# A change to a kernel

A Trainium2 kernel in raw Bass. Each change is traced through the code before it is run; then its result is given, and at the end why.

## The inputs

From the reference program:

~~~python
D_MODEL = 1024
BATCH = 1
SEQ = 256
DEPTH = 2
CHUNK = 64
N_META = 16
N_PAD = CHUNK - N_META
N_MIXERS = 2
RMS_EPS = 1e-6
L2_EPS = 1e-6
GDN_QK_HEADS = 8
GDN_V_HEADS = 16
GDN_HEAD_DIM = 128
GDN_CONV = 4
GDN_KEY_DIM = GDN_QK_HEADS * GDN_HEAD_DIM
GDN_VAL_DIM = GDN_V_HEADS * GDN_HEAD_DIM
GDN_QKV_DIM = 2 * GDN_KEY_DIM + GDN_VAL_DIM
GDN_IN = GDN_QKV_DIM + GDN_VAL_DIM + 2 * GDN_V_HEADS
ML_HEADS = 4
ML_QK_DIM = 128
ML_V_DIM = 256
ML_GATE_CAP = 15.0
ML_QK_TOT = ML_HEADS * ML_QK_DIM
ML_V_TOT = ML_HEADS * ML_V_DIM
ML_IN = 2 * ML_QK_TOT + 2 * ML_V_TOT + 2 * ML_HEADS
FFN_DIM = 2816
FFN_CONV = 3
N_GDN_LAYERS = (DEPTH + 1) // 2
N_ML_LAYERS = DEPTH // 2
CONV_WIDTH = 512
CONV_K = 3
SWA_HEADS = 8
SWA_KV_HEADS = 2
SWA_HEAD_DIM = 64
WINDOW = 128
SWA_BLOCK = 128
GLA_HEADS = 4
GLA_DK = 64
GLA_DV = 128
GLA_GATE_RANK = 16
GLA_GATE_TAU = 16.0
GLA_CHUNK = 64
MLA_HEADS = 4
MLA_Q_RANK = 256
MLA_KV_RANK = 128
MLA_NOPE = 64
MLA_ROPE = 32
MLA_V = 128
MLA_BLOCK = 128
def setup_inputs(seed=0):
    out = dict(first_inputs(seed))
    for name, value in second_inputs(seed + 1).items():
        if name != "x":
            out[name + "_2"] = value
    return out
def setup_inputs(seed=0):
    import zlib
    import numpy as np
    out = dict(_drawn_inputs(seed))
    spreads = {}
    factors = {'ev_sinks_2': 8.0,
     'od_gla_w_gate_2': 3.784,
     'od_gla_b_gate_2': 8.0,
     'od_gla_norm_g_2': 8.0,
     'od_mla_q_norm_g_2': 8.0,
     'od_mla_kv_norm_g_2': 8.0}
    for name, (base, spread) in spreads.items():
        noise = np.random.default_rng([zlib.crc32(name.encode()), seed]).standard_normal(out[name].shape)
        drawn = base * np.exp(spread * noise) if base else spread * noise
        out[name] = __import__('jax').numpy.asarray(drawn.astype(out[name].dtype))
    for name, factor in factors.items():
        out[name] = (out[name] * factor).astype(out[name].dtype)
    return out
~~~

## The kernel

This version passes the check below. Parts that the changes do not touch are left out, as marked.

~~~python
from contextlib import ExitStack
import numpy as np
import concourse.bass as bass
from concourse import mybir
from concourse.alu_op_type import AluOpType as ALU
F32 = mybir.dt.float32
F32R = mybir.dt.float32r
ACT = mybir.ActivationFunctionType
AX = mybir.AxisListType.X
P = 128
D = 1024
KC = D // P
N_META, SEQ = 16, 256
T1 = N_META + SEQ
T2 = SEQ
# ... lines 16 to 36 left out
WORK = 6720
SLOTS = 4
AHEAD = 3
BLOCK = 8 * P
class Steps:
    def __init__(self, sem, table, key):
        self.sem, self.seen = sem, 0
# ... lines 44 to 46 left out
    def mark(self, name):
        self.seen += 1
        base, turns = self.loop or (0, 1)
        self.table[name] = (base, self.seen, turns)
        return self.sem, 1
    def repeat(self, turns):
        return _Repeat(self, turns)
    def at(self, name, i=None):
        if not self.counted and name not in self.table:
            return self.sem, 1
        base, seen, turns = self.table[name]
        per_turn = self.table.get(("per turn", base), 0)
        if i is None:
            return self.sem, base + (turns - 1) * per_turn + seen
        return self.sem, i * per_turn + (base + seen)
# ... lines 62 to 67 left out
        s.loop, s.seen = (self.base, self.turns), 0
# ... lines 69 to 72 left out
        s.seen, s.loop = self.base + self.turns * s.seen, None
# ... lines 74 to 96 left out
PHASES = [("gdn_in", "tiles", 48), ("gdn_out", "wide", 16), ("up0", "tiles", 44), ("down0", "wide", 22),
          ("ml_in", "tiles", 25), ("ml_out", "wide", 8), ("up1", "tiles", 44), ("down1", "wide", 22),
          ("ev_in", "tiles", 18), ("ev_out", "wide", 8), ("up2", "tiles", 44), ("down2", "wide", 22),
          ("od_in", "tiles", 17), ("od_out", "wide", 8), ("up3", "tiles", 44), ("down3", "wide", 22)]
FIRST_BLOCK, _n = {}, 0
for _name, _kind, _count in PHASES:
    FIRST_BLOCK[_name] = _n
    _n += _count
NBLOCKS = _n
COUNT = {n: c for n, _, c in PHASES}
# ... lines 107 to 118 left out
    same = np.where(q <= r, 0, NEG).astype(np.float32)
# ... lines 120 to 145 left out
def lay_out(a):
# ... lines 147 to 152 left out
        both = np.stack([gate.reshape(D, FC, P), up.reshape(D, FC, P)], 2).reshape(D, 2 * f)
# ... lines 154 to 157 left out
    gates, values, inputs = (ev[:, 512 * s:512 * s + 512] for s in range(3))
    both = np.stack([values.reshape(D, 4, P), inputs.reshape(D, 4, P)], 2).reshape(D, 1024)
# ... lines 160 to 194 left out
        both = np.stack([cw[:, :f].reshape(4, FC, P), cw[:, f:].reshape(4, FC, P)], 2).reshape(4, 2 * f)
# ... lines 196 to 219 left out
    last = np.concatenate([a["ln_ffn_g_2"][1], a["ln_ffn_b_2"][1]])[None]
# ... lines 221 to 225 left out
def build(nc, stream, params, consts, mla, last_in, hs_in, out, table):
    ctx = ExitStack()
    def sb(name, shape):
        return ctx.enter_context(nc.sbuf_tensor(name, shape, F32))
    def sem(name):
        return ctx.enter_context(nc.semaphore(name))
    def shared(name, shape, other, other_shape):
        with nc.sbuf_tensor(name, shape, F32) as first:
            pass
        return first, ctx.enter_context(nc.sbuf_tensor(other, other_shape, F32R))
    raw = sb("raw", [P, SLOTS, BLOCK])
    whi_f, whi = shared("whi_f", [P, SLOTS, BLOCK], "whi", [P, SLOTS, BLOCK])
    wlo_f, wlo = shared("wlo_f", [P, SLOTS, BLOCK], "wlo", [P, SLOTS, BLOCK])
    par = sb("par", [P, NPARAM])
    con = sb("con", [P, NCONST])
    hs = sb("hs_sb", [P, KC, T1])
    xf, xs = shared("xf", [P, 2 * KC, T1], "xs", [P, 2 * KC, T1])
    y = sb("y", [P, KC, T1])
    sq, sqr = shared("sq", [P, KC, T1], "sqr", [P, KC, T1])
    rs, rsr = shared("rs", [P, 2, T1], "rsr", [P, 2, T1])
    egr = ctx.enter_context(nc.sbuf_tensor("egr", [P, T1], F32R))
    pickr = ctx.enter_context(nc.sbuf_tensor("pickr", [P, 16], F32R))
    identr = ctx.enter_context(nc.sbuf_tensor("identr", [P, P], F32R))
    negr = ctx.enter_context(nc.sbuf_tensor("negr", [P, P], F32R))
    stripr = ctx.enter_context(nc.sbuf_tensor("stripr", [P, 63], F32R))
    head_v = sb("head_v", [P, 256])
    tabs = sb("tabs", [P, NCH * GROWS + 6 * NCH * GV])
# ... lines 253 to 259 stand in the diff
        return par[0:rows, lo:lo + n]
    def cn(name, rows=P, lo=0, cols=None):
        a, b = CAT[name]
        return con[0:rows, a + lo:a + lo + cols if cols else b]
    ones, ident = cn("ones"), cn("ident")
    PLAIN = range(FIRST_BLOCK["gdn_in"] + 2 * GK + GV + AHEAD, FIRST_BLOCK["gdn_out"])
    NATIVE = 2
    def splits(n):
        return n + 1 - NATIVE - (len(PLAIN) if n >= PLAIN.stop else 0)
# ... lines 269 to 274 left out
    block_loaded = [sem(f"block_loaded{s}") for s in range(SLOTS)]
    hi_split = sem("hi_split")
    block_split = sem("block_split")
    block_used = sem("block_used")
# ... lines 279 to 282 left out
    def S(phase, engine):
        key = f"{phase}_{engine}"
        if key not in steps:
            steps[key] = Steps(sem(key), table, key)
        return steps[key]
    def sp_stream(sp):
# ... lines 289 to 292 left out
        for s in range(SLOTS):
# ... lines 294 to 296 left out
            sp.dma_start(raw[:, s, :], stream[s]).then_inc(block_loaded[s], 16)
        rounds = NBLOCKS // SLOTS
        r0, r1 = PLAIN.start // SLOTS, -(-PLAIN.stop // SLOTS)
        for s in range(SLOTS):
            if s < NATIVE:
                sp.wait_ge(block_used, s + 1)
            else:
                sp.wait_ge(block_split, splits(s))
            sp.dma_start(raw[:, s, :], stream[SLOTS + s]).then_inc(block_loaded[s], 16)
        with sp.Fori(0, r0 - 1) as r:
            for s in range(SLOTS):
                sp.wait_ge(block_split, r * SLOTS + splits(SLOTS + s))
                sp.dma_start(raw[:, s, :], stream[r * SLOTS + (2 * SLOTS + s)]).then_inc(block_loaded[s], 16)
        for n in range(r0 * SLOTS, r1 * SLOTS):
            if n in PLAIN:
                sp.wait_ge(block_used, n + 1)
            else:
                sp.wait_ge(block_split, splits(n))
            sp.dma_start(raw[:, n % SLOTS, :], stream[n + SLOTS]).then_inc(block_loaded[n % SLOTS], 16)
        with sp.Fori(0, rounds - 1 - r1) as r:
            for s in range(SLOTS):
                sp.wait_ge(block_split, r * SLOTS + splits(r1 * SLOTS + s))
                sp.dma_start(raw[:, s, :], stream[r * SLOTS + ((r1 + 1) * SLOTS + s)]).then_inc(block_loaded[s], 16)
# ... lines 320 to 335 stand in the diff
        return FIRST_BLOCK[phase] + AHEAD
    def fifth(phase):
        return FIRST_BLOCK[phase] + AHEAD + 1
    def split_all(engine, split, phase, lo=0, count=None):
        b0 = FIRST_BLOCK[phase] + AHEAD + lo
        n = min(count or COUNT[phase] - lo, NBLOCKS - b0)
        if n >= 16:
            with engine.Fori(0, n // 8) as i:
                for j in range(8):
                    split(engine, b0 + j, i)
        for j in range(n // 8 * 8 if n >= 16 else 0, n):
            split(engine, b0 + j)
    def three(out_, slot, c, hi, lo, start, stop):
        w = slice(c * P, (c + 1) * P)
        nc.tensor.matmul(out_, whi[:, slot, w], hi, start=start, stop=False)
        nc.tensor.matmul(out_, whi[:, slot, w], lo, start=False, stop=False)
        return nc.tensor.matmul(out_, wlo[:, slot, w], hi, start=False, stop=stop)
    def pe_tiles(pe, phase, g0, name, count=None, meanwhile=lambda k: None, behind=None):
        b0, n = FIRST_BLOCK[phase], count or COUNT[phase]
        T = cols(phase)
        mm = nc.tensor.matmul
        if phase == "gdn_in":
            native_pe(pe, phase, g0, name)
        for k in range(KC + 1 if phase != "gdn_in" else 0):
            if k < KC:
# ... lines 361 to 378 stand in the diff
            g = g0 + j
            pe.wait_ge(block_split, i * 8 + splits(b0 + j))
            pe.wait_ge(bank_free, i * 8 + (g + 1))
            C = asked(j) if phase == "ml_in" else T
            for k in range(KC):
                if between and k == 6:
                    between(pe)
                last = three(bank[g % 8][:, C], (b0 + j) % SLOTS, k, xs[:, k, C], xs[:, KC + k, C], k == 0, k == KC - 1)
            last.then_inc(block_used, 1)
        head = AHEAD if phase != "gdn_in" else NATIVE
        if behind:
            tile(AHEAD, 0, behind)
            head = AHEAD + 1
# ... lines 392 to 401 left out
        return TB if phase in ("up2", "od_in", "up3") else T2
# ... lines 403 to 410 left out
    def rhs_out(g, phase):
        return bank[g % 8][:, cols(phase)]
    def wide_done(engine, phase, m):
        if m < 7:
            engine.wait_ge(*S("wide", "pe").at(f"{phase}_m{m}"))
        else:
            engine.wait_ge(block_used, used_after(phase))
    ML_HALF = 24
    OD_HALF = (24, 25, 26, 27, 0, 1, 2, 3, 28, 29, 30, 31, 4, 5, 6, 7)
    FIRST_ROWS = {"gdn_out": (3, (range(5), range(5, 8))), "ml_out": (2, (range(5), range(5, 8))), "ev_out": (2, (range(2, 8), range(2))), "od_out": (3, (range(2), range(4, 8), range(2, 4)))}
    def pe_wide(pe, phase, g0, ready, bank_ready=lambda pe, b: None, between=lambda pe, k: None):
        b0, n = FIRST_BLOCK[phase], COUNT[phase]
        T = cols(phase)
        half = {"ml_out": range(ML_HALF, ML_HALF + 16), "od_out": OD_HALF}.get(phase, range(48))
        def rows(k, i=None, ms=range(8), done=True):
            at = k if i is None else i * 8 + k
            lo = n + k if i is None else i * 8 + (n + k)
            pe.wait_ge(block_split, (0 if i is None else i * 8) + splits(b0 + k))
            ready(pe, k, i)
            for m in ms:
                if k == 0 and i is None:
                    pe.wait_ge(bank_free, g0 + m + 1)
                    bank_ready(pe, (g0 + m) % 8)
                last = three(rhs_out(g0 + m, phase), (b0 + k) % SLOTS, m, hf[:, half[at] if i is None else at, T], hf[:, half[lo] if i is None else lo, T], k == 0, k == n - 1)
                if i is None and k == n - 1 and m < 7:
# ... lines 436 to 447 stand in the diff
            for ms in groups:
                for k in range(together):
# ... lines 450 to 457 stand in the diff
            pe.wait_ge(*S("norm", "act").at(f"{name}_{m}"))
            last = nc.tensor.matmul(bank[g % 8][:, 0:T], ones, src(m), start=(m == 0), stop=(m == KC - 1))
        last.then_inc(*S("norm", "pe").mark(name))
    def act_scale(act, name, g, dst, T, count, eps, lo=0, meanwhile=lambda: None):
        act.wait_ge(*S("norm", "pe").at(name))
        nc.scalar.activation(dst, bank[g % 8][:, lo:T], ACT.Ln, bias=eps, scale=1.0 / count).then_inc(bank_free, 1)
# ... lines 464 to 484 left out
    def native_pe(pe, phase, g0, name):
        b0 = FIRST_BLOCK[phase]
        for j in range(NATIVE):
            pe.wait_ge(block_loaded[(b0 + j) % SLOTS], 16)
            pe.wait_ge(bank_free, g0 + j + 1)
            for k in range(KC):
                last = nc.tensor.matmul(rhs_out(g0 + j, phase), raw[:, (b0 + j) % SLOTS, k * P:(k + 1) * P], mix[:, k, :], start=(k == 0), stop=(k == KC - 1))
            last.then_inc(block_used, 1)
# ... lines 493 to 504 left out
    def first_dve(dve, name, row):
# ... lines 506 to 516 left out
        nc.vector.tensor_tensor(row_t, bank[(G[name] + 1) % 8][0:GROWS, 0:T1], rs[0:GROWS, 0, :], ALU.mult).then_inc(bank_free, 1)
# ... lines 518 to 523 left out
    def native_dve(dve, phase, g0):
        for j in range(NATIVE):
            dve.wait_ge(block_used, FIRST_BLOCK[phase] + j + 1)
            u = rhs_out(g0 + j, phase)
            nc.vector.tensor_tensor(u, u, rs[:, 0, :], ALU.mult).then_inc(*S("gin", "dve").mark(f"u{j}"))
    def pre_act_hi(act, name):
        for m in range(KC):
            act.wait_ge(*S("norm", "dve").at(f"{name}_x{m}"))
            nc.scalar.activation(xs[:, m, :], y[:, m, :], ACT.Copy).then_inc(*S("norm", "act").mark(f"{name}_hi{m}"))
    def mix_act(act, name, src, n, ready):
        ready(act)
        for k in range(n):
            nc.scalar.activation(hf[:, k, 0:src(k).shape[1]], src(k), ACT.Copy).then_inc(*S("norm", "act").mark(f"{name}_hi{k}"))
    def mix_dve(dve, name, src, n, ready):
        ready(dve)
        for k in range(n):
            T = src(k).shape[1]
# ... lines 541 to 549 left out
    def sums_pe(pe, name, src, g, parts, T, lo=0):
        for m, first, last_one in parts:
            if first:
                pe.wait_ge(bank_free, g + 1)
            who, mark, ap = src(m)
            pe.wait_ge(*S("norm", who).at(mark))
            last = nc.tensor.matmul(bank[g % 8][:, lo:T], ones, ap, start=first, stop=last_one)
        if last_one:
            last.then_inc(*S("norm", "pe").mark(name))
    def post_src(name):
        lo = POST_FIRST[name]
        def src(m):
            return ("dve", f"{name}_sum{FIRST_SUM - 1}", sq[:, 0, lo:T1]) if m == 0 else ("act", f"{name}_{m}", sq[:, m, lo:T1])
# ... lines 563 to 566 left out
    def post_act(act, name, g, phase):
# ... lines 568 to 573 left out
        nc.scalar.activation(rs[:, 1, lo:T1], bank[g % 8][:, lo:T1], ACT.Ln, bias=eps_1, scale=1.0 / D).then_inc(*S("norm", "act").mark(f"{name}_ln"))
        act.wait_ge(*S("norm", "act").at(f"{name}_ln"))
        nc.scalar.activation(rs[:, 1, lo:T1], rs[:, 1, lo:T1], ACT.Exp, scale=-0.5).then_inc(*S("norm", "act").mark(f"{name}_scale"))
    def post_dve(dve, name, g, row, split):
# ... lines 578 to 582 left out
        for m in range(1, FIRST_SUM):
# ... lines 584 to 586 left out
            nc.vector.tensor_tensor(sq[:, 0, lo:T1], sq[:, 0, lo:T1], sq[:, m, lo:T1], ALU.add).then_inc(*v.mark(f"{name}_sum{m}"))
# ... lines 588 to 592 left out
    def add_y(dve, name, m):
        v, t = S("norm", "dve"), slice(POST_FIRST[name], T1)
        g, row = banked[name]
        if m < IN_BANK:
            nc.vector.tensor_tensor(y[:, m, t], y[:, m, t], rs[:, 1, t], ALU.mult).then_inc(*v.mark(f"{name}_y{m}"))
        else:
            nc.vector.scalar_tensor_tensor(y[:, m, t], bank[(g - 8 + m) % 8][:, t], pv("norm_w", row * KC + m), rs[:, 1, t], ALU.mult, ALU.mult
                                           ).then_inc(*v.mark(f"{name}_y{m}"))
        dve.wait_ge(*v.at(f"{name}_y{m}"))
        if m >= IN_BANK:
            nc.vector.memset(w_bias[:, 0:1], 0.0).then_inc(bank_free, 2 if m == KC - 1 else 1)
        nc.vector.tensor_tensor(hs[:, m, t], hs[:, m, t], y[:, m, t], ALU.add).then_inc(*v.mark(f"{name}_h{m}"))
    def pair_sum(dve, name, m, T, lo=0):
        v = S("norm", "dve")
        dve.wait_ge(*S("norm", "act").at(f"{name}_{m}"))
        nc.vector.tensor_tensor(sq[:, m, lo:T], sq[:, m - 1, lo:T], sq[:, m, lo:T], ALU.add).then_inc(*v.mark(f"{name}_pair{m}"))
    def four_sum(dve, name, m, T, lo=0):
        v = S("norm", "dve")
        if m % 4 == 3:
            dve.wait_ge(*v.at(f"{name}_pair{m}"))
            nc.vector.tensor_tensor(sq[:, m, lo:T], sq[:, m - 2, lo:T], sq[:, m, lo:T], ALU.add).then_inc(*v.mark(f"{name}_four{m}"))
    def fours_in_wave(pe, name, g, T, lo=0):
        def src(m):
            return "dve", f"{name}_four{m}", sq[:, m, lo:T]
# ... lines 617 to 622 left out
    def fours_behind(name, g, T, lo=0):
        def src(m):
            return "dve", f"{name}_four{m}", sq[:, m, lo:T]
        return lambda pe: sums_pe(pe, name, src, g, ((3, True, False), (7, False, True)), T, lo)
    def next_dve(dve, post, name, row, phase):
        t = slice(PRE_FIRST[name], T1)
        def lo(m):
            dve.wait_ge(*S("norm", "act").at(f"{name}_hi{m}"))
            nc.vector.scalar_tensor_tensor(xs[:, KC + m, t], hs[:, m, t], pv("norm_w", row * KC + m), xs[:, m, t].bitcast(F32),
                                           ALU.mult, ALU.subtract).then_inc(*S("norm", "dve").mark(f"{name}_lo{m}"))
# ... lines 633 to 644 left out
    def next_act(act, post, name, row, g, phase):
        t = slice(PRE_FIRST[name], T1)
        split_hi(act, fourth(phase))
        for m in range(KC):
            act.wait_ge(*S("norm", "dve").at(f"{post}_h{m}"))
            nc.scalar.activation(xs[:, m, t], hs[:, m, t], ACT.Copy, scale=pv("norm_w", row * KC + m)).then_inc(*S("norm", "act").mark(f"{name}_hi{m}"))
# ... lines 651 to 665 left out
    def last_act(act, post, name):
        for m in range(KC):
            act.wait_ge(*S("norm", "dve").at(f"{post}_h{m}"))
            nc.scalar.activation(xs[:, m, 0:T2], X(m), ACT.Copy).then_inc(*S("norm", "act").mark(f"{name}_hi{m}"))
# ... lines 670 to 722 left out
        st, v, b0, c0 = S("ffn", "act"), S("ffn", "dve"), FIRST_BLOCK[f"up{f}"], CONV0[f"up{f}"]
# ... lines 724 to 764 left out
    def ffn_dve(dve, f, g0):
        st, a_, b0 = S("ffn", "dve"), S("ffn", "act"), FIRST_BLOCK[f"up{f}"]
        T = T1 if f < 2 else T2
# ... lines 768 to 799 left out
        st, t = S("ffn", "pool"), slice(FFN_OUT[f], T1 if f < 2 else T2)
# ... lines 801 to 817 left out
    def ffn_ready(f):
        def ready(pe, k, i):
            c = 8 + CONV0[f"up{f}"] + 2 * (k + 1)
            pe.wait_ge(conv_taken, c if i is None else i * 16 + c)
# ... lines 822 to 830 left out
    def used_after(phase):
        return FIRST_BLOCK[phase] + COUNT[phase]
    at = lambda ap, c: ap[:, CHUNKS[c][0]:CHUNKS[c][0] + CHUNKS[c][1]]
# ... lines 834 to 860 left out
    c_tmp, st = early[:, 768:800], early[:, 800:804]
# ... lines 862 to 912 left out
        pl, c0 = S("gdn", "pool"), CONV0["gdn_in"]
# ... lines 914 to 930 left out
    def gdn_in_dve(dve):
        st_, g0, b0 = S("gin", "dve"), G["gdn_in"], FIRST_BLOCK["gdn_in"]
# ... lines 933 to 939 left out
    def gdn_in_act(act):
        st_, g0, b0, c0 = S("gin", "act"), G["gdn_in"], FIRST_BLOCK["gdn_in"], CONV0["gdn_in"]
# ... lines 942 to 977 left out
    def gdn_pe(pe):
        m, v, a_, pl = S("gdn", "pe"), S("gdn", "dve"), S("gdn", "act"), S("gdn", "pool")
        mm, tr = nc.tensor.matmul, nc.tensor.transpose
# ... lines 981 to 1215 left out
        def values(n):
            k, c = ORDER[n]
            if n < 2:
                pe.wait_ge(*a_.at("u64_0"))
                pe.wait_ge(*v.at("u64_0"))
            if n == 1:
                pe.wait_ge(*a_.at("z14"))
            if n == 8:
                pe.wait_ge(*a_.at("u64_1"))
                pe.wait_ge(*v.at("u64_1"))
            if n > 1:
                pe.wait_ge(*a_.at(f"v{n - 2}"))
            pe.wait_ge(*v.at(f"d{n}"))
            for a in range(2):
                last = mm(bank[2 + n % 2][:, a * P:(a + 1) * P], AU[:, 2 * (2 * k + a) + c - 1, :], d_buf[n % 3][:, a * P:(a + 1) * P], start=True, stop=True)
            last.then_inc(*m.mark(f"v{n}"))
# ... lines 1232 to 1291 left out
        same = [g for g in range(h) if row_bank(g) == row_bank(h)]
# ... lines 1293 to 1302 left out
        m, v, a_, pl = S("gdn", "pe"), S("gdn", "dve"), S("gdn", "act"), S("gdn", "pool")
# ... lines 1304 to 1476 left out
        m, v, a_, pl = S("gdn", "pe"), S("gdn", "dve"), S("gdn", "act"), S("gdn", "pool")
# ... lines 1478 to 1627 left out
        nc.vector.tensor_tensor(hf[:, 16 + k, :], big[:, 32 + k, :], hf[:, k, :].bitcast(F32), ALU.subtract).then_inc(*S("norm", "dve").mark(f"gdn_lo{k}"))
# ... lines 1629 to 1634 left out
        m, v, a_, pl = S("gdn", "pe"), S("gdn", "dve"), S("gdn", "act"), S("gdn", "pool")
# ... lines 1636 to 1762 left out
        act.wait_ge(*((bank_free, 8 + G["ml_in"] + t + 1) if t < ML_FIRST else S("ml", "dve").at(f"tile{t}")))
# ... lines 1764 to 1766 left out
        b0 = FIRST_BLOCK["ml_in"]
# ... lines 1768 to 1776 left out
    def ml_tile_pe(pe, t):
# ... lines 1778 to 1785 left out
        last.then_inc(block_used, 1)
    def ml_tokens_pe(pe):
        m, v = S("ml", "pe"), S("ml", "dve")
        pe.wait_ge(*v.at("m"))
        pe.wait_ge(bank_free, 8 + G["ml_in"] + 8)
# ... lines 1791 to 1793 left out
    def ml_weights_pe(pe, h):
# ... lines 1795 to 1799 left out
        nc.tensor.matmul(ML_B[:, Q0:T1], sel, work[:, 6 * T1 + Q0:7 * T1], start=True, stop=True).then_inc(*m.mark(f"rows{h}"))
# ... lines 1801 to 1804 left out
    def ml_values_pe(pe, h):
# ... lines 1806 to 1809 left out
        if h == 0:
            pe.wait_ge(bank_free, 8 + G["ml_in"] + 12)
# ... lines 1812 to 1818 left out
    def ml_outputs_pe(pe, h):
        m, v, a_, pl = S("ml", "pe"), S("ml", "dve"), S("ml", "act"), S("ml", "pool")
        if h == 0:
            pe.wait_ge(bank_free, 8 + G["ml_in"] + 13)
# ... lines 1823 to 1863 left out
    def ml_act(act):
# ... lines 1865 to 1875 left out
        def values(h):
            for d in range(2):
                act.wait_ge(*m.at(f"vt{h}{d}"))
                bk = VB[h][d]
                A(vt[:, 0:2, d * P:(d + 1) * P], bk[:, 0:256].rearrange("p (b d) -> p b d", b=2), ACT.Copy).then_inc(*a_.mark(f"vta{h}{d}"))
                A(vt[0:16, 2, d * P:(d + 1) * P], bk[0:16, 256:384], ACT.Copy).then_inc(*a_.mark(f"vt{h}{d}"))
# ... lines 1882 to 1891 left out
        def scale(h):
            act.wait_ge(*v.at(f"t{h}"))
            A(rden, rden, ACT.Ln, scale=1.0 / MV).then_inc(*a_.mark(f"ln{h}"))
            act.wait_ge(*a_.at(f"ln{h}"))
            A(rden, rden, ACT.Exp, scale=-0.5).then_inc(*a_.mark(f"rs{h}"))
        def high(h):
            for k in (2 * h, 2 * h + 1):
                act.wait_ge(*v.at(f"o{k // 2}{k % 2}"))
                A(hf[:, ML_HALF + k, Q0:T1], mix[:, k, Q0:T1], ACT.Copy).then_inc(*S("norm", "act").mark(f"ml_hi{k}"))
# ... lines 1901 to 1923 left out
    def ml_dve(dve):
        m, v, a_ = S("ml", "pe"), S("ml", "dve"), S("ml", "act")
        ts, stt, tt = nc.vector.tensor_scalar, nc.vector.scalar_tensor_tensor, nc.vector.tensor_tensor
        def weights(h):
# ... lines 1928 to 1930 left out
            for b, (lo, n) in enumerate(JB):
                ts(zbuf[0:n, OFF[b]:OFF[b] + T1 - QLO[b]], ML_A[0:n, QLO[b]:T1], work[0:n, 2180 + 4 * b + h:2181 + 4 * b + h], 0.0,
                   ALU.subtract, ALU.max).then_inc(*v.mark(f"Z{h}" if b == 2 else f"Z{h}{b}"))
# ... lines 1934 to 1944 left out
        def total(h):
# ... lines 1946 to 1949 left out
            stt(rden, d_sq, RMS_EPS * MV, ML_F[:, Q0:T1], ALU.mult, ALU.add).then_inc(*v.mark(f"t{h}"))
        def scaled(h):
            dve.wait_ge(*a_.at(f"rs{h}"))
# ... lines 1953 to 1991 left out
                    low(0)
                ml_tile_dve(dve, 17 + 3 * h)
        for h in (2, 3):
            gated(h)
            low(h)
# ... lines 1997 to 2002 stand in the diff
        for h in range(MH):
            pool.wait_ge(*v.at(f"P{h}"))
            for b, (lo, n) in enumerate(JB):
                d = QLO[b] - lo
                o = pbuf[h % 2][0:n, OFF[b]:OFF[b] + n - d]
# ... lines 2008 to 2028 stand in the diff
            if phase:
                nc.scalar.activation(xs[:, m, 0:T2], yt(m), ACT.Copy, scale=gain[:, m:m + 1]).then_inc(*a_.mark(f"{name}_hi{m}"))
            nc.scalar.activation(sqt(m), yt(m), ACT.Square).then_inc(*a_.mark(f"{name}v_{m}"))
            if phase and m == 4:
                split_hi(act, fourth(phase))
        act.wait_ge(bank_free, 8 + g + 1)
        if phase and phase != "od_in":
# ... lines 2036 to 2056 stand in the diff
        if phase:
# ... lines 2058 to 2064 stand in the diff
                ).then_inc(*st.mark(f"{name}_lo{m}"))
        dve.wait_ge(*S("norm", "pe").at(name + "m"))
        for m in range(KC):
            stt(yt(m), bank[g % 8][:, 0:T2], -1.0 / D, yt(m), ALU.mult, ALU.add).then_inc(*st.mark(f"{name}_c{m}"))
            if m == KC - 1:
                dve.wait_ge(*st.at(f"{name}_c{m}"))
# ... lines 2071 to 2073 left out
            if phase == "od_in" and m % 2 == 0 and m:
                pair_sum(dve, name + "v", m - 1, T2)
            if phase == "od_in" and m == 5:
# ... lines 2077 to 2093 left out
    def residual_dve(dve, n, which, layer):
        st = S("norm", "dve")
        dve.wait_ge(*S("norm", "act").at(f"ln{n}v_scale"))
        for m in range(KC):
            nc.vector.scalar_tensor_tensor(yt(m), yt(m), pv(which, 2 * layer * KC + m), rs[:, 0, 0:T2], ALU.mult, ALU.mult
                                           ).then_inc(*st.mark(f"ln{n}_g{m}"))
    def residual_act(act, n, which, layer):
        for m in range(KC):
            act.wait_ge(*S("norm", "dve").at(f"ln{n}_g{m}"))
            nc.scalar.activation(X(m), yt(m), ACT.Identity, bias=pv(which, (2 * layer + 1) * KC + m)).then_inc(*S("norm", "act").mark(f"ln{n}_x{m}"))
    PHASE_BEFORE = {"up2": "ev_out", "od_in": "down2", "up3": "od_out"}
    EV_FIRST = 6
    def ev_in_act(act):
        g0, b0 = G["ev_in"], FIRST_BLOCK["ev_in"]
        for t in range(EV_FIRST):
            split_hi(act, b0 + t + TAIL)
            act.wait_ge(block_used, b0 + t + 1)
            nc.scalar.activation(big[:, 12 + t, 0:T2], bank[(g0 + t) % 8][:, 0:T2], ACT.Copy).then_inc(bank_free, 1)
# ... lines 2112 to 2116 left out
    def od_tile_pe(pe, t):
        n = FIRST_BLOCK["od_in"] + t
        pe.wait_ge(block_split, splits(n))
        if t < OD_FIRST + 2:
            pe.wait_ge(bank_free, G["od_in"] + t + 1)
# ... lines 2122 to 2125 left out
        last.then_inc(block_used, 1)
# ... lines 2127 to 2137 left out
    def od_copied(engine, t):
        engine.wait_ge(*((bank_free, 8 + G["od_in"] + t + 1) if t < OD_FIRST else S("od", "act").at(f"tile{t}")))
    def od_product(dve, t):
        u = od_bank(t)[:, 0:T2]
        dve.wait_ge(block_used, FIRST_BLOCK["od_in"] + t + 1)
        nc.vector.tensor_tensor(u, u, rs[:, 0, 0:T2], ALU.mult).then_inc(*S("od", "dve").mark(f"u{t}"))
# ... lines 2144 to 2161 left out
    def swa_scores(pe, j):
# ... lines 2163 to 2165 left out
        if j == 0:
            pe.wait_ge(bank_free, 8 + G["ev_out"])
# ... lines 2168 to 2200 left out
    def ev_tile_pe(pe, j):
        n = FIRST_BLOCK["ev_in"] + j
        pe.wait_ge(block_split, splits(n))
# ... lines 2204 to 2209 left out
        last.then_inc(block_used, 1)
# ... lines 2211 to 2213 left out
    def even_pe(pe):
        ev_tile_pe(pe, 6)
        pe.wait_ge(bank_free, 8 + G["ev_out"])
# ... lines 2217 to 2237 left out
    def even_act(act):
        v, m, a_ = S("swa", "dve"), S("swa", "pe"), S("swa", "act")
        A = nc.scalar.activation
        b0 = FIRST_BLOCK["ev_in"]
        def tile(j):
            split_hi(act, b0 + j + TAIL)
            if j < 14 and j % 2 == 0:
                act.wait_ge(block_used, b0 + j + 1)
# ... lines 2246 to 2263 left out
        def high(k):
            A(hf[:, k, 0:T2], mix[:, k, 0:T2], ACT.Copy).then_inc(*S("norm", "act").mark(f"ev_hi{k}"))
# ... lines 2266 to 2294 left out
        b0 = FIRST_BLOCK["ev_in"]
# ... lines 2296 to 2403 left out
        mm = nc.tensor.matmul
# ... lines 2405 to 2459 left out
        mm = nc.tensor.matmul
# ... lines 2461 to 2469 left out
        mm, upto = nc.tensor.matmul, cn("upto")
# ... lines 2471 to 2486 left out
        mm, m, v, a_ = nc.tensor.matmul, S("gla", "pe"), S("gla", "dve"), S("gla", "act")
# ... lines 2488 to 2531 left out
    def odd_act(act):
# ... lines 2533 to 2598 left out
        def values():
            out_(1)
            act.wait_ge(*m.at("vt"))
            for j in range(2):
                A(vg[:, j, :], OD_C[2 + j][:, :], ACT.Copy).then_inc(*a_.mark(f"vt{j}"))
# ... lines 2604 to 2631 left out
        m, v, a_, pl = S("gla", "pe"), S("gla", "dve"), S("gla", "act"), S("gla", "pool")
# ... lines 2633 to 2704 left out
        a_, pl = S("gla", "act"), S("gla", "pool")
# ... lines 2706 to 2736 left out
        mm, a_ = nc.tensor.matmul, S("mla", "act")
# ... lines 2738 to 2742 left out
        m, v, a_, mm = S("mla", "pe"), S("mla", "dve"), S("mla", "act"), nc.tensor.matmul
# ... lines 2744 to 2758 left out
        m, v, mm = S("mla", "pe"), S("mla", "dve"), nc.tensor.matmul
# ... lines 2760 to 2804 left out
    def mla_rope_key(dve):
# ... lines 2806 to 2812 left out
        for h in range(4):
            tt(krot[h][64:96], krr[64:96], tmp96[64:96], ALU.add).then_inc(*v.mark(f"kr{h + 2}"))
    def mla_rope_queries(dve):
# ... lines 2816 to 2818 left out
        for h in range(4):
# ... lines 2820 to 2824 left out
            tt(qrot[h], qrot[h], tmp96, ALU.add).then_inc(*v.mark(f"q{h}"))
    def mla_masked(dve, n):
# ... lines 2827 to 2833 left out
        for b in range(n + 1):
            nc.vector.scalar_tensor_tensor(pr[:, b * per:(b + 1) * per, :], MS[n][b][:, :].rearrange("p (u w) -> p u w", u=per), 96 ** -0.5, mk,
                                           ALU.mult, ALU.add).then_inc(*v.mark(f"s{n}_{b}"))
# ... lines 2837 to 2856 left out
    def last_pe(pe, ready):
        phase = "down3"
        g0, b0, n, m = G[phase], FIRST_BLOCK[phase], COUNT[phase], S("last", "pe")
        acc = lambda c, d: bank[(g0 + 4 + 2 * c + d) % 8][:, :]
        tok = lambda c: slice(c * P, (c + 1) * P)
        mm = nc.tensor.matmul
        pe.wait_ge(*S("ffn", "act").at("x"))
        for q, (c, d) in enumerate(QUARTERS):
            pe.wait_ge(bank_free, g0 + q + 1)
# ... lines 2866 to 2873 left out
        def row(k):
            pe.wait_ge(block_split, splits(b0 + k))
            ready(pe, k, None)
            h, w = hidden(k), weights(k)
            for c in range(2):
                for d in range(2):
                    if k == 0:
                        pe.wait_ge(bank_free, g0 + 4 + 2 * c + d + 1)
# ... lines 2882 to 2885 left out
            last.then_inc(block_used, 1)
        for k in range(n - LAST_ROWS):
            row(k)
        for c, d in QUARTERS:
            for k in range(n - LAST_ROWS, n):
                if (c, d) == QUARTERS[0]:
                    pe.wait_ge(block_split, splits(b0 + k))
# ... lines 2893 to 2898 left out
    def last_norm_dve(dve):
        v, m, a_, g0 = S("last", "dve"), S("last", "pe"), S("last", "act"), G["down3"]
# ... lines 2901 to 2903 left out
        for c in range(2):
            for d in range(2):
                dve.wait_ge(*m.at(f"y{c}{d}"))
                dve.wait_ge(*a_.at(f"x{c}{d}"))
                nc.vector.tensor_tensor(last_out[c][d], acc(c, d), last_out[c][d], ALU.add).then_inc(*v.mark(f"y{c}{d}"))
# ... lines 2909 to 2913 left out
            for d in range(2):
                stt(last_out[c][d], last_out[c][d], last_mean[c][:, 0:1], last_gain[d], ALU.subtract, ALU.mult).then_inc(*v.mark(f"c{c}{d}"))
            dve.wait_ge(*a_.at(f"rs{c}"))
            for d in range(2):
                dve.wait_ge(*v.at(f"c{c}{d}"))
                stt(last_out[c][d], last_out[c][d], last_scale[c], last_beta[d], ALU.mult, ALU.add).then_inc(*v.mark(f"o{c}{d}"))
# ... lines 2920 to 2923 left out
    def last_norm_act(act):
        v, a_ = S("last", "dve"), S("last", "act")
        for c in range(2):
            act.wait_ge(*v.at(f"mv{c}"))
            nc.scalar.activation(last_scale[c], last_scale[c], ACT.Ln, bias=eps_ln).then_inc(*a_.mark(f"ln{c}"))
            act.wait_ge(*a_.at(f"ln{c}"))
            nc.scalar.activation(last_scale[c], last_scale[c], ACT.Exp, scale=-0.5).then_inc(*a_.mark(f"rs{c}"))
# ... lines 2931 to 2948 left out
    def _(pool):
        nc.gpsimd.memset(head_v[:, :], 1.0).then_inc(*S("init", "pool").mark("ones"))
        nc.gpsimd.memset(con_eps[:, 2:3], LN_EPS).then_inc(*S("init", "pool").mark("epsln"))
        nc.gpsimd.memset(con_eps[:, 0:1], RMS_EPS).then_inc(*S("init", "pool").mark("eps"))
        nc.gpsimd.memset(con_eps[:, 1:2], RMS_EPS * GD * L2_EPS).then_inc(*S("init", "pool").mark("epsq"))
        gdn_squares_pool(pool)
        gdn_pool(pool)
# ... lines 2956 to 2963 stand in the diff
        nc.scalar.preload_act_table_set(LN_EXP)
        act.wait_ge(*S("init", "pool").at("epsq"))
        first_act(act, "pre0", G["pre0"])
        act.wait_ge(loaded, 16)
        act.wait_ge(con_loaded, 16)
# ... lines 2969 to 2974 left out
        split_all(act, split_hi, "gdn_out", 1, COUNT["gdn_out"] - 2)
# ... lines 2976 to 2979 left out
        split_all(act, split_hi, "down0", 1, COUNT["down0"] - 2)
        nc.scalar.preload_act_table_set(LN_EXP)
        post_act(act, "post1", G["post1"], "down0")
        next_act(act, "post1", "pre2", 4, G["pre2"], "ml_in")
        ml_in_act(act)
        ml_act(act)
        split_all(act, split_hi, "ml_out", 1, COUNT["ml_out"] - 2)
# ... lines 2987 to 2989 left out
        ffn_act(act, 1, G["up1"])
        split_all(act, split_hi, "down1", 1, COUNT["down1"] - 2)
        nc.scalar.preload_act_table_set(LN_EXP)
        post_act(act, "post3", G["post3"], "down1")
        last_act(act, "post3", "b2")
# ... lines 2995 to 3013 stand in the diff
        act.dma_start(last_rows, last_in).then_inc(last_loaded, 16)
        ffn_act(act, 3, G["up3"])
        residual_tokens_act(act)
        split_all(act, split_hi, "down3", 2)
        nc.scalar.preload_act_table_set(LN_EXP)
        last_norm_act(act)
    @block.vector
    def _(dve):
        nc.vector.memset(rs[:, 0, 0:1], 0.0).then_inc(bank_free, 8)
        nc.vector.memset(rs[:, 1, 0:1], 0.0).then_inc(conv_taken, 8)
# ... lines 3024 to 3029 left out
        post_dve(dve, "post0", G["post0"], 1, lambda: split_lo(dve, used_after("gdn_out") + AHEAD - 1))
        next_dve(dve, "post0", "pre1", 2, "up0")
        ffn_dve(dve, 0, G["up0"])
        split_all(dve, split_lo, "down0", 1, COUNT["down0"] - 2)
        post_dve(dve, "post1", G["post1"], 3, lambda: split_lo(dve, used_after("down0") + AHEAD - 1))
        next_dve(dve, "post1", "pre2", 4, "ml_in")
        ml_gates_dve(dve)
        ml_dve(dve)
        split_all(dve, split_lo, "ml_out", 1, COUNT["ml_out"] - 2)
        post_dve(dve, "post2", G["post2"], 5, lambda: split_lo(dve, used_after("ml_out") + AHEAD - 1))
        next_dve(dve, "post2", "pre3", 6, "up1")
        ffn_dve(dve, 1, G["up1"])
        split_all(dve, split_lo, "down1", 1, COUNT["down1"] - 2)
        post_dve(dve, "post3", G["post3"], 7, lambda: split_lo(dve, used_after("down1") + AHEAD - 1))
# ... lines 3044 to 3058 stand in the diff
    @block.tensor
    def _(pe):
        first_pe(pe, "pre0", G["pre0"])
        pe_tiles(pe, "gdn_in", G["gdn_in"], "pre0", 32)
        gdn_pe(pe)
        ln_behind = lambda n: fours_behind(f"ln{n}v", G[f"lv{n}"], T2)
        behind = lambda name: fours_behind(name, G[name], T1, PRE_FIRST[name])
        ln_wave = lambda n: fours_in_wave(pe, f"ln{n}v", G[f"lv{n}"], T2)
# ... lines 3067 to 3071 left out
        pe_tiles(pe, "ml_in", G["ml_in"], "pre2", ML_FIRST, behind=behind("pre2"))
# ... lines 3073 to 3082 left out
        pe_tiles(pe, "up2", G["up2"], "ln0", behind=ln_behind(0))
        pe_wide(pe, "down2", G["down2"], ffn_ready(2))
        ln_pe(pe, 1)
        pe_tiles(pe, "od_in", G["od_in"], "ln1", OD_FIRST, ln_wave(1))
# ... lines 3087 to 3089 left out
        pe_tiles(pe, "up3", G["up3"], "ln2", behind=ln_behind(2))
# ... lines 3091 to 3106 left out
~~~

## The check

Each version is built for the chip and then run in the instruction-level simulator with its race detector on. The run must end, and the outputs must be finite and agree with the reference within bounds. A version can fail by a data race, a semaphore race, a deadlock, NaN or inf, wrong values, a read of memory that it has not written, or a refusal by the build. The simulator fills memory that was never written with NaN and refuses most reads of bytes that still belong to an earlier tile.

## Change 1, to the kernel above

~~~diff
--- before.py
+++ after.py
@@ -253,7 +253,7 @@
     big, hf = shared("big", [P, 48, T1], "hf", [P, 48, T1])
     mix, mixr = shared("mix", [P, KC, T1], "mixr", [P, KC, T1])
     cv = sb("cv", [P, 8, T1])
-    work = sb("work", [P, WORK])
+    work, workr = shared("work", [P, WORK], "workr", [P, WORK])
     bank = [ctx.enter_context(nc.psum_tensor(f"bank{i}", [P, 512], F32)) for i in range(8)]
     def pv(name, k=0, n=1, rows=P):
         lo = AT[name][0] + k
@@ -320,16 +320,24 @@
         for n in range(rounds * SLOTS, NBLOCKS):
             sp.wait_ge(block_split, splits(n - SLOTS))
             sp.dma_start(raw[:, n % SLOTS, :], stream[n]).then_inc(block_loaded[n % SLOTS], 16)
+    TAIL_ROWS = 2
+    BEFORE_NORM = {"ev_out": "up2", "down2": "od_in", "od_out": "up3"}
+    ASIDE = {FIRST_BLOCK[after] + s: 2560 + 2 * BLOCK * (s - 1) for after in BEFORE_NORM.values() for s in (1, 2)}
+    hi_home = lambda n: workr[:, ASIDE[n]:ASIDE[n] + BLOCK] if n in ASIDE else whi[:, n % SLOTS, :]
+    lo_home = lambda n: workr[:, ASIDE[n] + BLOCK:ASIDE[n] + 2 * BLOCK] if n in ASIDE else wlo[:, n % SLOTS, :]
     def split_hi(act, n, i=0):
         s = n % SLOTS
         act.wait_ge(block_loaded[s], i * (16 * 8 // SLOTS) + 16 * (n // SLOTS + 1))
-        if n >= SLOTS:
+        if n >= SLOTS and n not in ASIDE:
             act.wait_ge(block_used, i * 8 + (n - SLOTS + 1))
-        nc.scalar.activation(whi[:, s, :], raw[:, s, :], ACT.Copy).then_inc(hi_split, 1)
+        nc.scalar.activation(hi_home(n), raw[:, s, :], ACT.Copy).then_inc(hi_split, 1)
     def split_lo(dve, n, i=0):
         s = n % SLOTS
         dve.wait_ge(hi_split, i * 8 + splits(n))
-        nc.vector.tensor_tensor(wlo[:, s, :], raw[:, s, :], whi[:, s, :].bitcast(F32), ALU.subtract).then_inc(block_split, 1)
+        nc.vector.tensor_tensor(lo_home(n), raw[:, s, :], hi_home(n).bitcast(F32), ALU.subtract).then_inc(block_split, 1)
+    def next_splits(engine, split, phase):
+        for n in (used_after(phase) + 1, used_after(phase) + 2):
+            split(engine, n)
     def sixth(phase):
         return FIRST_BLOCK[phase] + AHEAD + 2
     def fourth(phase):
@@ -361,18 +369,18 @@
                 w = slice(k * P, (k + 1) * P)
                 pe.wait_ge(*S("norm", "act").at(f"{name}_hi{k}"))
                 for j in range(AHEAD):
-                    o, s = rhs_out(g0 + j, phase), (b0 + j) % SLOTS
+                    o = rhs_out(g0 + j, phase)
                     if k == 0:
                         pe.wait_ge(block_split, splits(b0 + j))
                         pe.wait_ge(bank_free, g0 + j + 1)
-                    mm(o, whi[:, s, w], xs[:, k, T], start=(k == 0), stop=False)
-                    mm(o, wlo[:, s, w], xs[:, k, T], start=False, stop=False)
+                    mm(o, hi_home(b0 + j)[:, w], xs[:, k, T], start=(k == 0), stop=False)
+                    mm(o, lo_home(b0 + j)[:, w], xs[:, k, T], start=False, stop=False)
             if k:
                 meanwhile(k - 1)
                 w = slice((k - 1) * P, k * P)
                 pe.wait_ge(*S("norm", "dve").at(f"{name}_lo{k - 1}"))
                 for j in range(AHEAD):
-                    last = mm(rhs_out(g0 + j, phase), whi[:, (b0 + j) % SLOTS, w], xs[:, KC + k - 1, T], start=False, stop=(k == KC))
+                    last = mm(rhs_out(g0 + j, phase), hi_home(b0 + j)[:, w], xs[:, KC + k - 1, T], start=False, stop=(k == KC))
                     if k == KC:
                         last.then_inc(block_used, 1)
         def tile(j, i=0, between=None):
@@ -436,12 +444,24 @@
                     last.then_inc(*S("wide", "pe").mark(f"{phase}_m{m}"))
             if done:
                 last.then_inc(block_used, 1)
+        def tail(ks):
+            for k in ks:
+                pe.wait_ge(block_split, splits(b0 + k))
+                ready(pe, k, None)
+            for m in range(8):
+                for k in ks:
+                    last = three(rhs_out(g0 + m, phase), (b0 + k) % SLOTS, m, hf[:, half[k], T], hf[:, half[n + k], T], False, k == n - 1)
+                    if m == 7:
+                        last.then_inc(block_used, 1)
+                if m < 7:
+                    last.then_inc(*S("wide", "pe").mark(f"{phase}_m{m}"))
+        single = n - TAIL_ROWS if phase in BEFORE_NORM else n
         if n == 22:
             rows(0)
             with pe.Fori(0, 2) as i:
                 for k in range(1, 9):
                     rows(k, i)
-            for k in range(17, 22):
+            for k in range(17, single):
                 rows(k)
         else:
             together, groups = FIRST_ROWS.get(phase, (0, ()))
@@ -450,8 +470,10 @@
                     rows(k, None, ms, ms is groups[-1])
                     if ms is groups[0]:
                         between(pe, k)
-            for k in range(together, n):
+            for k in range(together, single):
                 rows(k)
+        if single < n:
+            tail(range(single, n))
     def pe_sum(pe, name, g, src, T):
         pe.wait_ge(bank_free, g + 1)
         for m in range(KC):
@@ -1997,6 +2019,7 @@
     def ml_pool(pool):
         v, pl = S("ml", "dve"), S("ml", "pool")
         nc.gpsimd.memset(work[:, 5 * T1:7 * T1], 0.0).then_inc(*pl.mark("clear_rows"))
+        pool.wait_ge(block_used, FIRST_BLOCK["ml_in"] + AHEAD)
         nc.gpsimd.memset(vt[:, 2, :], 0.0).then_inc(*pl.mark("clear_vt"))
         for q in pbuf:
             nc.gpsimd.memset(q[:, LAST:WIDE], 0.0).then_inc(*pl.mark("clear"))
@@ -2008,21 +2031,25 @@
                 nc.gpsimd.tensor_tensor(o, o, cn("upto")[0:n, d:n], ALU.mult).then_inc(*pl.mark(f"P{h}" if b == 2 else f"P{h}{b}"))
     X = lambda k: hs[:, k, N_META:T1]
     yt, sqt = (lambda m: y[:, m, 0:T2]), (lambda m: sq[:, m, 0:T2])
-    YSUM = 3
     def ln_src(name):
-        def src(m):
-            return ("dve", f"{name}_ysum{YSUM - 1}", rs[:, 1, 0:T2]) if m == 0 else ("dve", f"{name}_y{m}", yt(m))
-        return src
+        return lambda m: {3: ("pool", f"{name}_ysum3", sqt(0)), 6: ("dve", f"{name}_ysum6", sqt(1)), 7: ("dve", f"{name}_y7", yt(7))}[m]
+    def ln_pool(pool, n):
+        name, pl, v = f"ln{n}", S("norm", "pool"), S("norm", "dve")
+        for m in range(1, 4):
+            pool.wait_ge(*v.at(f"{name}_y{m}"))
+            if m > 1:
+                pool.wait_ge(*pl.at(f"{name}_ysum{m - 1}"))
+            nc.gpsimd.tensor_tensor(sqt(0), yt(0) if m == 1 else sqt(0), yt(m), ALU.add).then_inc(*pl.mark(f"{name}_ysum{m}"))
+        pool.wait_ge(*pl.at(f"{name}_ysum3"))
     def ln_pe(pe, n):
         name, g = f"ln{n}", G[f"lm{n}"]
-        sums_pe(pe, name + "m", ln_src(name), g, ((0, True, False), (3, False, False), (4, False, False), (5, False, False),
-                                                  (6, False, False), (7, False, True)), T2)
+        sums_pe(pe, name + "m", ln_src(name), g, ((3, True, False), (6, False, False), (7, False, True)), T2)
         keep_clock(pe, g + 1, 8)
     def ln_act(act, n, which, layer, phase):
         name, g, a_ = f"ln{n}", G[f"lm{n}"], S("norm", "act")
         gain, beta = (pv(which, (2 * layer + s) * KC, KC) for s in range(2))
         if phase:
-            act.wait_ge(block_used, used_after(PHASE_BEFORE[phase]) - 1)
+            act.wait_ge(block_used, used_after(PHASE_BEFORE[phase]) - TAIL_ROWS)
             nc.scalar.activation(xs[:, 0:KC, T2:TB], alone(beta, 2), ACT.Copy).then_inc(*a_.mark(f"{name}_bhi"))
         for m in range(KC):
             act.wait_ge(*S("norm", "dve").at(f"{name}_c{m}"))
@@ -2036,21 +2063,22 @@
             split_hi(act, fifth(phase))
             split_hi(act, sixth(phase))
         act_scale(act, name + "v", g + 1, rs[:, 0, 0:T2], T2, D, eps_ln, meanwhile=lambda: split_hi(act, fifth(phase)) if phase == "od_in" else None)
-    def ln_dve(dve, n, which, layer, phase, wide, split):
+    def ln_dve(dve, n, which, layer, phase, wide):
         name, g = f"ln{n}", G[f"lm{n}"]
         st, a_ = S("norm", "dve"), S("norm", "act")
         stt = nc.vector.scalar_tensor_tensor
         gain, beta = (pv(which, (2 * layer + s) * KC, KC) for s in range(2))
-        total = rs[:, 1, 0:T2]
+        total = sqt(1)
         for m in range(KC):
             wide_done(dve, wide, m)
             stt(yt(m), X(m), ALPHA, bank[(g - 8 + m) % 8][:, 0:T2], ALU.mult, ALU.add).then_inc(*st.mark(f"{name}_y{m}"))
-            if 1 <= m < YSUM:
+            if 5 <= m < KC - 1:
                 dve.wait_ge(*st.at(f"{name}_y{m}"))
-                if m > 1:
+                if m > 5:
                     dve.wait_ge(*st.at(f"{name}_ysum{m - 1}"))
-                nc.vector.tensor_tensor(total, yt(0) if m == 1 else total, yt(m), ALU.add).then_inc(*st.mark(f"{name}_ysum{m}"))
+                nc.vector.tensor_tensor(total, yt(4) if m == 5 else total, yt(m), ALU.add).then_inc(*st.mark(f"{name}_ysum{m}"))
             if m == 1:
+                dve.wait_ge(*st.at(f"{name}_y0"))
                 nc.vector.memset(w_bias[:, 0:1], 0.0).then_inc(bank_free, 1)
         dve.wait_ge(*st.at(f"{name}_y{KC - 1}"))
         nc.vector.memset(w_bias[:, 0:1], 0.0).then_inc(bank_free, 7)
@@ -2058,7 +2086,6 @@
             dve.wait_ge(*a_.at(f"{name}_bhi"))
             nc.vector.tensor_tensor(xs[:, KC:2 * KC, T2:TB], alone(beta, 2), xs[:, 0:KC, T2:TB].bitcast(F32), ALU.subtract
                                     ).then_inc(*st.mark(f"{name}_blo"))
-            split()
         def lo(m):
             dve.wait_ge(*a_.at(f"{name}_hi{m}"))
             stt(xs[:, KC + m, 0:T2], yt(m), gain[:, m:m + 1], xs[:, m, 0:T2].bitcast(F32), ALU.mult, ALU.subtract
@@ -2956,8 +2983,11 @@
         ffn_pool(pool, 0, G["up0"])
         ml_pool(pool)
         ffn_pool(pool, 1, G["up1"])
+        ln_pool(pool, 0)
         ffn_pool(pool, 2, G["up2"])
+        ln_pool(pool, 1)
         odd_pool(pool)
+        ln_pool(pool, 2)
         ffn_pool(pool, 3, G["up3"])
     @block.scalar
     def _(act):
@@ -2995,19 +3025,22 @@
         ev_in_act(act)
         nc.scalar.preload_act_table_set(LN_EXP)
         even_act(act)
-        split_all(act, split_hi, "ev_out", 1)
+        split_all(act, split_hi, "ev_out", 1, COUNT["ev_out"] - 3)
+        next_splits(act, split_hi, "ev_out")
         nc.scalar.preload_act_table_set(LN_EXP)
         ln_act(act, 0, "ln_mix", 0, 'up2')
         nc.scalar.preload_act_table_set(SILU)
         ffn_act(act, 2, G["up2"])
         residual_act(act, 0, "ln_mix", 0)
-        split_all(act, split_hi, "down2", 2)
+        split_all(act, split_hi, "down2", 2, COUNT["down2"] - 4)
+        next_splits(act, split_hi, "down2")
         nc.scalar.preload_act_table_set(LN_EXP)
         ln_act(act, 1, "ln_ffn", 0, 'od_in')
         act.wait_ge(block_used, used_after("down2"))
         act.dma_start(MLAW, mla).then_inc(mla_loaded, 16)
         odd_act(act)
-        split_all(act, split_hi, "od_out", 1)
+        split_all(act, split_hi, "od_out", 1, COUNT["od_out"] - 3)
+        next_splits(act, split_hi, "od_out")
         nc.scalar.preload_act_table_set(LN_EXP)
         ln_act(act, 2, "ln_mix", 1, 'up3')
         nc.scalar.preload_act_table_set(SILU)
@@ -3044,15 +3077,18 @@
         last_dve(dve, "post3", "b2")
         split_all(dve, split_lo, "ev_in", 1, EV_FIRST)
         even_dve(dve)
-        split_all(dve, split_lo, "ev_out", 1, COUNT["ev_out"] - 2)
-        ln_dve(dve, 0, "ln_mix", 0, 'up2', "ev_out", lambda: split_lo(dve, used_after("ev_out") + AHEAD - 1))
+        split_all(dve, split_lo, "ev_out", 1, COUNT["ev_out"] - 3)
+        next_splits(dve, split_lo, "ev_out")
+        ln_dve(dve, 0, "ln_mix", 0, 'up2', "ev_out")
         ffn_dve(dve, 2, G["up2"])
         residual_dve(dve, 0, "ln_mix", 0)
-        split_all(dve, split_lo, "down2", 2, COUNT["down2"] - 3)
-        ln_dve(dve, 1, "ln_ffn", 0, 'od_in', "down2", lambda: split_lo(dve, used_after("down2") + AHEAD - 1))
+        split_all(dve, split_lo, "down2", 2, COUNT["down2"] - 4)
+        next_splits(dve, split_lo, "down2")
+        ln_dve(dve, 1, "ln_ffn", 0, 'od_in', "down2")
         odd_dve(dve)
-        split_all(dve, split_lo, "od_out", 1, COUNT["od_out"] - 2)
-        ln_dve(dve, 2, "ln_mix", 1, 'up3', "od_out", lambda: split_lo(dve, used_after("od_out") + AHEAD - 1))
+        split_all(dve, split_lo, "od_out", 1, COUNT["od_out"] - 3)
+        next_splits(dve, split_lo, "od_out")
+        ln_dve(dve, 2, "ln_mix", 1, 'up3', "od_out")
         ffn_dve(dve, 3, G["up3"])
         split_all(dve, split_lo, "down3", 2)
         last_norm_dve(dve)
~~~

### Trace

1. Diff by hunk.
 - `work` gains a float32r twin `workr`, [P, 6720].
 - `ASIDE` maps blocks +1 and +2 of up2, od_in and up3 to `workr`. `hi_home`/`lo_home` choose the place, and `split_hi` drops its `block_used` wait for those blocks. `next_splits` is new.
 - The first wave of `pe_tiles` reads through `hi_home`/`lo_home`.
 - `pe_wide` gets `tail`: the last two rows go bank by bank, touching banks, "wide" marks and `block_used`.
 - `ml_pool` gains a `block_used` wait before clearing `vt`.
 - `ln_src`, `ln_pool`, `ln_pe`, `ln_dve`: the mean's partial sums move to `sqt(0)` (Pool) and `sqt(1)` (DVE). `rs[:, 1]` is no longer the total, and there is a new "norm_pool" semaphore.
 - `ln_act` waits for `used_after - 2`. `split()` leaves `ln_dve`.
 - Pool, ACT and DVE programs: calls and split counts.

2. Bounds and space. BLOCK is 1024. For s=1 hi is 2560:3584 and lo 3584:4608; for s=2 hi is 4608:5632 and lo 5632:6656. The end, 6656, is below 6720, and the four ranges are disjoint. `shared` closes the first allocation and then opens the second over it, so `workr` costs no extra space and names the same bytes as `work`. ACT Copy into a float32r tensor is what `whi` received. In bounds.

3. Are the same blocks split once each, in order, on both engines? For ev_out, `split_all` starts at FIRST+3+1 with count 8-3=5: FIRST+4 to FIRST+8, the last being up2+0. `next_splits` gives `used_after`+1 and +2, which is up2+1 and up2+2. Old ACT covered FIRST+4 to +10, the same seven. Old DVE covered six plus the block `used_after+2` inside `ln_dve`, the same seven. For down2 lo=2 and count=18: FIRST+5 to FIRST+22. The Fori does two turns of eight (5 to 20), then 21 and 22; 22 is od_in+0, then +1, +2. The base numbers inside the Fori, 5 to 12, are not `ASIDE` keys, so no loop turn picks the wrong home. od_out is like ev_out. Counts of `hi_split` and `block_split` therefore keep their meaning.

4. Do all readers use the right home? The first wave runs j=0,1,2 with `AHEAD` = 3, so +1 and +2 are read only there, by three matmuls through the homes. `tile` and `three` read `whi`/`wlo` for j of 3 and above. `od_tile_pe` and `fourth`/`fifth`/`sixth` concern later blocks. Block +0 stays in its slot. The column slice `[:, w]` of a 1024-wide home reaches 7*128 to 1024. Consistent.

5. Slot safety after skipping a block. up2+5 shares a slot with up2+1; its split waits `block_used >= n-3`, that is up2+2. The bytes in that `whi` slot are from up2-3, consumed long before. `raw` is refilled only after `block_split` passes `splits(n)`, and the DVE subtraction that feeds it reads `raw` and the new home. That closes it.

6. `tail` by hand, ev_out: n=8, `single`=6. Rows 0 and 1 go by groups, then 2 to 5; `tail(6,7)`. For each m, k=6 runs with stop False, k=7 with stop True. Each m is its own bank, `rhs_out(g0+m)`, so DVE reading bank m while PE writes m+1 meets no bank conflict. The m<7 mark rides on the last matmul of k=7; at m=7 both k increments of `block_used` are attached. The printed condition in `rows` marks only at k==n-1, which is no longer reached, so no mark is doubled. down2: rows 0, Fori 1 to 16, then 17 to 19, tail 20 and 21; 22 rows. Indices `half[k]`, `half[n+k]` match `at` and `lo` of `rows`.

7. Could the late `block_used` of the tail hang something? up2+0's split waits for up2-3, which is row 4 done; single rows reach row 5. The tail's own blocks 6 and 7 need rows 2 and 3 done. For od_in+0 the wait is od_in-3, row 18; single rows reach 19. Loads of +1 and +2 need only splits of the tail's blocks. `ln_act` waits `used_after-2`, reached at row n-3. `fourth` needs the whole phase, but it comes inside `ln_act` after c4. DVE runs the splits of `split_all` and `next_splits` before `ln_dve`, and none of them needs the tail. No cycle.

8. The mean. Pool: m=1 adds y0 and y1 into `sqt(0)`, then y2, y3, waiting on each `y{m}` and each own sum. DVE: m=5 adds y4 and y5 into `sqt(1)`, m=6 adds y6, after waits on y6 and ysum5. PE adds ysum3, ysum6 and y7: eight terms, each once. `first` is on entry 3 and `last_one` on 7, and each operand has its wait. Pool reads only SBUF, which is legal. The DVE wait on y5 covers y4, since ScalarE/VectorE queues are strict FIFO and the marks count on one semaphore.

9. Can anything overwrite the sums early? `sqt(0)` and `sqt(1)` get ACT Squares after `c{m}`, which waits on `name + "m"` from PE, which waited on both sums. DVE rewrites `yt` only after that mark, so Pool's reads are finished. Before: Pool waits for y1, behind a complete wide phase. Ordered.

10. The removed wait on y1 at m=1: the memset now waits on y0, and its single `bank_free` increment releases only bank g-8, which y0 read. The other seven wait for y7. `keep_clock(pe, g + 1, 8)` follows matmuls that waited on y7, so the bank of y1 is read by then.

11. Pool order: ln 0, ffn 2, ln 1, odd, ln 2, ffn 3, matching the layers. The new wait in `ml_pool` needs three ml_in tiles, which the printed lines feed from ACT and DVE. It holds nothing PE needs first.

12. Who else holds `work[2560:6656]`? ACT writes it without a PE wait of its own, but after the +0 split and after `even_act`, `ffn_act`/`residual_act`, or `odd_act` on its queue; that split waits for row 4 or row 18. Could `ffn_pool` for rows 19 to 21 still use `work` there, or `MLAW` (`act.dma_start(MLAW, mla)`) or `last_rows` lie there while the aside blocks await PE? Their placements are in left-out lines. The wait before MLAW on all of down2 fits a place that down2 reads, such as `hf`; `last_rows` shows no wait in the printed lines. This cannot be settled here.

13. Forecast: no printed line shows a fault. The riskiest access is the aside write into `work` and its reads in the first wave; the waits on `block_split` close the producer side, while the sharing of `work` stays the open risk, a data race if it fails. A pass is the likelier result.

Verdict before the run: it passes the check (chance of passing: 69 in 100).

### Result

The version passed the check. It also gave the right result on a Trainium2 chip.

## Why change 1 passed

A near version failed with a data race:

~~~text
RaceCondition: Serialization hazard (Pool instruction with Q7 core 4 writing SBUF partitions 64-79 then Pool instruction with Q7 core 0 writing SBUF partitions 64-79): the earlier instruction is Pool instruction #295 and engine Pool is only synchronized with Pool instructions through #294 when the current instruction issues; two Q7 cores both reading, or both writing, the same 16 SBUF partitions at the same time can corrupt data and hang the Pool engine (seen on trn2 hardware). Make the Pool engine wait for the earlier instruction's completion before it issues the current one.
Earlier instruction:
[cut]
~~~

From that version to this one:

~~~diff
--- before.py
+++ after.py
@@ -2041,4 +2041,5 @@
                 pool.wait_ge(*pl.at(f"{name}_ysum{m - 1}"))
             nc.gpsimd.tensor_tensor(sqt(0), yt(0) if m == 1 else sqt(0), yt(m), ALU.add).then_inc(*pl.mark(f"{name}_ysum{m}"))
+        pool.wait_ge(*pl.at(f"{name}_ysum3"))
     def ln_pe(pe, n):
         name, g = f"ln{n}", G[f"lm{n}"]
~~~

The place where this could most easily have broken is the Pool queue just after `ln_pool(pool, 1)`. Its last add writes `sqt(0)`, i.e. `sq[:, 0, 0:T2]`, on all 128 partitions from partition 0, so Q7 core 4 writes partitions 64-79. A later Pool instruction whose operand starts at partition 64 gives those partitions to core 0. The Trainium skill's GPSIMD page states that consecutive Pool instructions are not a barrier between the cores.

The closing `pool.wait_ge(*pl.at(f"{name}_ysum3"))` stands after the loop and makes Pool wait for that add before it issues anything else. Inside the loop the waits reach only `ysum{m - 1}`, so they cover `ysum1` and `ysum2` but not the last sum.

The near version differs by exactly that line. Its message reports Pool "only synchronized with Pool instructions through #294" when the instruction after #295 clashes. That fits #294 as the awaited `ysum2` and #295 as the unawaited `ysum3`, likely, since the instructions' text is cut. The second instruction is likely the first one in `odd_pool`, after `ln_pool(pool, 1)`; its lines are left out. The rule that two cores may not write the same 16 partitions unordered comes from the message.

The trace in hindsight. The forecast was right, but no step examined the wait after the loop; step 11 checked only the order of Pool's calls and the new `ml_pool` wait, and step 8 only the sums themselves.

Step 7 is false in "Loads of +1 and +2 need only splits of the tail's blocks": a load of block n waits for the split of n-4, so for up2 these are rows 5 and 6, and row 5 is not in the tail (6, 7); for od_in they are rows 19 and 20. No cycle follows.

Step 9 is false in "behind a complete wide phase": y1 waits only for the `m1` mark, with banks 2 to 7 possibly unfinished.

Step 12 rested on left-out lines; the passing run reported no race over `work`, so its doubt is settled for the simulator.

To carry over. When a change adds Pool adds over all partitions ahead of other Pool work, check that a wait or an explicit drain also covers the last add before the next Pool instruction with an operand starting at another partition, because such an operand assigns the same partitions to a different Q7 core.
